# A change to a kernel

A Trainium2 kernel in Tile for eight cores. Each change is traced through the code before it is run; then its result is given, and at the end why.

## The inputs

From the reference program:

~~~python
D_MODEL = 1024
BATCH = 1
SEQ = 512
DEPTH = 1
N_META = 16
CHUNK = 128
PAD = CHUNK - N_META
RET_HEADS = 4
RET_DK = D_MODEL // RET_HEADS
RET_DV = 2 * RET_DK
SB_HEADS = D_MODEL // 64
SB_DH = 64
D_FF = -(-8 * D_MODEL // (3 * 256)) * 256
ROPE_BASE = 10000.0
NORM_EPS = 1e-6
GN_EPS = 1e-5
PROJ_SPLIT = (
    RET_HEADS * RET_DK,
    RET_HEADS * RET_DK,
    RET_HEADS * RET_DV,
    RET_HEADS * RET_DV,
    SB_HEADS * SB_DH,
    SB_HEADS * SB_DH,
    SB_HEADS * SB_DH,
    D_MODEL,
    D_MODEL,
)
PROJ_WIDTH = sum(PROJ_SPLIT)
kernel_name = "hybrid_retention_stickbreaking_block"
_drawn_inputs = setup_float32
def setup_float32(seed: int = 0) -> dict:
    key = jax.random.key(0)
    ks = jax.random.split(key, 12)
    f32 = jnp.float32
    nrm = lambda k, shape, fan: jax.random.normal(k, shape, f32) * (fan ** -0.5)
    gain = lambda k: 1.0 + 0.02 * jax.random.normal(k, (DEPTH, D_MODEL), f32)
    return {
        "x": jax.random.normal(ks[0], (BATCH, SEQ, D_MODEL), f32),
        "meta_tokens": jax.random.normal(ks[1], (N_META, D_MODEL), f32),
        "w_in": nrm(ks[2], (DEPTH, D_MODEL, PROJ_WIDTH), D_MODEL),
        "w_ret_out": nrm(ks[3], (DEPTH, RET_HEADS * RET_DV, D_MODEL), RET_HEADS * RET_DV),
        "w_sb_out": nrm(ks[4], (DEPTH, SB_HEADS * SB_DH, D_MODEL), SB_HEADS * SB_DH),
        "w_out": nrm(ks[5], (DEPTH, D_MODEL, D_MODEL), D_MODEL),
        "w_ffn_in": nrm(ks[6], (DEPTH, D_MODEL, 2 * D_FF), D_MODEL),
        "w_ffn_out": nrm(ks[7], (DEPTH, D_FF, D_MODEL), D_FF),
        "norm_mix_pre": gain(ks[8]),
        "norm_mix_post": gain(ks[9]),
        "norm_ffn_pre": gain(ks[10]),
        "norm_ffn_post": gain(ks[11]),
    }
def setup_float32(seed=0):
    import zlib
    import numpy as np
    out = dict(_drawn_inputs(seed))
    spreads = {}
    factors = {'norm_mix_post': 3.466, 'norm_ffn_pre': 3.518, 'norm_ffn_post': 4.904}
    for name, (base, spread) in spreads.items():
        noise = np.random.default_rng([zlib.crc32(name.encode()), seed]).standard_normal(out[name].shape)
        drawn = base * np.exp(spread * noise) if base else spread * noise
        out[name] = __import__('jax').numpy.asarray(drawn.astype(out[name].dtype))
    for name, factor in factors.items():
        out[name] = (out[name] * factor).astype(out[name].dtype)
    return out
def setup_inputs():
    return {k: jnp.asarray(v).astype(jnp.bfloat16) for k, v in setup_float32(0).items()}
~~~

## The kernel

This version passes the check below.

~~~python
import numpy as np
import ml_dtypes
from concourse import mybir, bass
AF = mybir.ActivationFunctionType
ALU = mybir.AluOpType
BF = mybir.dt.bfloat16
F32 = mybir.dt.float32
ALL = [list(range(8))]
NEG = -1.0e30
def input_shard_spec():
    return {}
def _tables():
    bf = ml_dtypes.bfloat16
    half = 128
    inv = 10000.0 ** (-np.arange(half, dtype=np.float64) / half)
    pos = np.concatenate([np.arange(512) + 16, np.arange(16)]).astype(np.float64)
    ang = inv[:, None] * pos[None, :]
    rot = np.concatenate([np.cos(ang), np.sin(ang)], axis=1)
    decay = np.zeros((4, 128, 1024))
    s = np.arange(128)[:, None].astype(np.float64)
    t = np.arange(512)[None, :].astype(np.float64)
    for h in range(4):
        lg = np.log1p(-(2.0 ** (-5.0 - h)))
        decay[h, :, :512] = np.where(t >= s, np.exp(lg * np.maximum(t - s, 0)), 0.0) / 16.0
        decay[h, :16, 512:] = np.exp(lg * (16 + t - s[:16])) / 16.0
    i = np.arange(128)
    ident = np.eye(128)
    tri = -(i[:, None] >= i[None, :]).astype(np.float64)
    ones = -np.ones((128, 128))
    mask = np.where(i[:, None] >= i[None, :], NEG, 0.0)
    pair = (i[:, None] % 64 == i[None, :] % 64).astype(np.float64)
    seg = lambda n: np.concatenate([np.full((n, 16), v) for v in (1, 0, 2, 0)], axis=1)
    trim = np.zeros((128, 64))
    trim[0:16, 0:16] = trim[32:48, 32:48] = tri[:16, :16]
    mats = np.concatenate([ident, tri, ones, mask, trim, -1.0 * (seg(128) == 1), -1.0 * (seg(128) == 2), np.zeros((128, 64)), pair], axis=1)
    return rot.astype(bf), decay.astype(bf), mats.astype(bf)
def kernel(tc, ins, outs):
    nc = tc.nc
    rot_np, decay_np, mats_np = _tables()
    rot_d = nc.inline_tensor(rot_np, name="rot_tab")
    decay_d = nc.inline_tensor(decay_np, name="decay_tab")
    mats_d = nc.inline_tensor(mats_np, name="mats_tab")
    pid = nc.sync.partition_id()
    head = pid // 2
    x, meta = ins["x"], ins["meta_tokens"]
    w_in = ins["w_in"]
    import contextlib
    with contextlib.ExitStack() as es:
        es.enter_context(tc.manual_schedule(engines={mybir.EngineType.PE}))
        pool = es.enter_context(tc.sbuf_pool(name="sb", bufs=1))
        ps = es.enter_context(tc.psum_pool(name="ps", bufs=8))
        tags = {"rn": "w_sq", "th": "w_sq", "u": "w_sk", "sgx": "w_sk", "sgo": "w_sv", "gown": "xm", "gall": "rsb", "ysnd": "rot", "traw": "dec", "tg": "dec", "tall": "junk2", "aall": "w_rv", "w_fo1": "w_ro", "ms_": "sqT", "mg": "skT", "uT": "graw", "xs": "t0", "h2all": "t0", "w_fo2": "w_so", "hnT": "t3", "rall": "t3",
                "w_rk": "t4", "w_fa": "t4", "w_rq": "t5", "w_fb": "t5", "r1": "t6", "tha": "t6", "r2": "t7", "sa": "t7",
                "r3": "t8", "act": "t8", "tmpp1": "ta", "tmpp3": "ta", "krc": "tb", "qrc": "tb",
                "krs": "tc", "qrs": "tc", "kraw": "td", "h1": "td", "qraw": "te", "yall": "te"}
        def T(shape, dt, name):
            return pool.tile(shape, dt, name=name, tag=tags.get(name, name))
        def P(shape=(128, 512), dt=F32):
            return ps.tile(list(shape), dt, name="bank", tag="bank")
        load = nc.sync.dma_start
        def after(ld, other):
            tc.add_manual_dep(ld.ins, other.ins.name, mybir.DependencyInfo(mybir.DependencyClass.Sync, mybir.DependencyReason.DATA), reason="load after exchange")
        mats = T([128, 7, 128], BF, "mats")
        xs = T([128, 4, 1024], BF, "xs")
        load(out=xs[:, 0, :], in_=x[0, 0:128, :])
        nc.scalar.dma_start(out=mats[:], in_=mats_d[:, :].rearrange("p (a b) -> p a b", a=7))
        for c in range(1, 4):
            load(out=xs[:, c, :], in_=x[0, 128 * c:128 * (c + 1), :])
        xm = T([48, 1024], BF, "xm")
        nc.gpsimd.memset(xm[:], 0.0)
        nc.scalar.dma_start(out=xm[0:16, :], in_=meta[:, :])
        nc.scalar.dma_start(out=xm[32:48, :], in_=meta[:, :])
        ident, tri, nones, mask = (mats[:, i, :] for i in range(4))
        trim = mats[:64, 4, 0:64]
        nonem = (mats[:, 4, 64:128], mats[:, 5, 0:64])
        gpre = T([128, 8], BF, "gpre")
        nc.scalar.dma_start(out=gpre[:], in_=ins["norm_mix_pre"][0, :].rearrange("(k p) -> p k", p=128))
        def wload(name, col0, n, mult):
            t = T([128, 8, n], BF, name)
            load(out=t[:], in_=w_in[0, :, bass.ds(mult * n + col0, n)].rearrange("(k p) c -> p k c", p=128))
            return t
        w_sq = wload("w_sq", 6144, 128, pid)
        w_sk = wload("w_sk", 7168, 128, pid)
        w_sv = wload("w_sv", 8192, 128, pid)
        w_rk = wload("w_rk", 1024, 256, head)
        w_rq = wload("w_rq", 0, 256, head)
        rot = T([128, 2, 528], BF, "rot")
        load(out=rot[:], in_=rot_d[:, :].rearrange("p (a t) -> p a t", a=2))
        w_rv = wload("w_rv", 2048, 256, pid)
        dec = T([128, 2, 512], BF, "dec")
        load(out=dec[:], in_=decay_d[bass.ds(head, 1), :, :].rearrange("o p (a t) -> p (o a) t", a=2))
        w_rg = wload("w_rg", 4096, 256, pid)
        w_ga = wload("w_ga", 9216, 128, pid)
        w_gb = wload("w_gb", 10240, 128, pid)
        xo = T([128, 512], BF, "xo")
        gmp = T([128, 512], BF, "gmp")
        gfp = T([128, 512], BF, "gfp")
        for h in range(2):
            load(out=xo[64 * h:64 * h + 64, :], in_=x[0, bass.ds(pid * 64, 64), 512 * h:512 * h + 512])
            load(out=gmp[64 * h:64 * h + 64, :], in_=ins["norm_mix_post"][0:1, 512 * h:512 * h + 512].to_broadcast([64, 512]))
            load(out=gfp[64 * h:64 * h + 64, :], in_=ins["norm_ffn_post"][0:1, 512 * h:512 * h + 512].to_broadcast([64, 512]))
        gffn = T([128, 8], BF, "gffn")
        load(out=gffn[:], in_=ins["norm_ffn_pre"][0, :].rearrange("(k p) -> p k", p=128))
        w_so = T([128, 8, 1024], BF, "w_so")
        load(out=w_so[:], in_=ins["w_sb_out"][0].rearrange("(k p) c -> p k c", p=128))
        w_ro = T([128, 16, 1024], BF, "w_ro")
        for a in range(2):
            load(out=w_ro[:, 8 * a:8 * a + 8, :], in_=ins["w_ret_out"][0, 1024 * a:1024 * a + 1024, :].rearrange("(k p) c -> p k c", p=128))
        w_o = T([128, 8, 1024], BF, "w_o")
        load(out=w_o[:], in_=ins["w_out"][0, :, :].rearrange("(k p) c -> p k c", p=128))
        nhalf = T([128, 8], F32, "nhalf")
        nc.gpsimd.memset(nhalf[:], -0.5)
        hnT = T([128, 8, 560], BF, "hnT")
        junk = T([128, 1024], BF, "junk")
        junk2 = T([128, 1024], BF, "junk2")
        gpf = T([128, 8], F32, "gpf")
        nc.vector.tensor_copy(gpf[:], gpre[:])
        ssq = T([128, 5], F32, "ssq")
        nc.gpsimd.memset(ssq[:], 1.0)
        identf = T([128, 128], F32, "identf")
        pairm = T([128, 128], F32, "pairm")
        pts = [P((128, 2, 512), BF) for _ in range(4)]
        ptm = P((128, 8, 48), BF)
        def square(eng, src, p, c):
            if eng == "a":
                nc.scalar.activation(junk[:p], src, AF.Square, accum_out=ssq[:p, c:c + 1])
            else:
                nc.vector.scalar_tensor_tensor(junk2[:p], src, 1.0, src, op0=ALU.mult, op1=ALU.mult, accum_out=ssq[:p, c:c + 1])
        for c in range(4):
            for k in range(8):
                nc.tensor.transpose(pts[k // 2][:, k % 2, 128 * c:128 * c + 128], xs[:, c, 128 * k:128 * k + 128], ident)
        for k in range(8):
            nc.tensor.transpose(ptm[:, k, :], xm[:, 128 * k:128 * k + 128], ident[:48, :48])
        square("a", xs[:, 0, :], 128, 0)
        square("d", xs[:, 1, :], 128, 1)
        square("a", xs[:, 2, :], 128, 2)
        for k in range(8):
            if k % 2 == 0:
                nc.scalar.activation(hnT[:, k, 0:512], pts[k // 2][:, k % 2, :], AF.Copy, scale=gpf[:, k:k + 1])
            else:
                nc.vector.tensor_scalar(hnT[:, k, 0:512], pts[k // 2][:, k % 2, :], gpf[:, k:k + 1], None, op0=ALU.mult)
        square("d", xs[:, 3, :], 128, 3)
        square("a", xm[:], 48, 4)
        nc.vector.tensor_tensor(hnT[:, :, 512:560], ptm[:], gpre[:].unsqueeze(2).to_broadcast([128, 8, 48]), op=ALU.mult)
        nc.gpsimd.tensor_copy(identf[:], ident)
        nc.gpsimd.tensor_copy(pairm[:], mats[:, 6, :])
        ms5 = T([128, 5], F32, "ms5")
        rs5 = T([128, 5], F32, "rs5")
        rsq = T([128, 5], F32, "rsq")
        nc.vector.tensor_scalar(ms5[:], ssq[:], 1.0 / 1024, 1e-6, op0=ALU.mult, op1=ALU.add)
        nc.gpsimd.tensor_tensor(rs5[:], ms5[:], nhalf[:, 0:5], op=ALU.pow)
        def projT(w, lo, with_meta=False):
            b = P()
            for k in range(8):
                nc.tensor.matmul(b[:], lhsT=w[:, k, lo:lo + 128], rhs=hnT[:, k, 0:512], start=k == 0, stop=k == 7)
            m = None
            if with_meta:
                m = P((128, 16))
                for k in range(8):
                    nc.tensor.matmul(m[:], lhsT=w[:, k, lo:lo + 128], rhs=hnT[:, k, 512:528], start=k == 0, stop=k == 7)
            return b, m
        def vproj(w, n, mm):
            per = 512 // n
            out = []
            for g in range(4 // per):
                b = P((128, per, n))
                for i in range(per):
                    c = g * per + i
                    for k in range(8):
                        nc.tensor.matmul(b[:, i, :], lhsT=hnT[:, k, 128 * c:128 * c + 128], rhs=w[:, k, :], start=k == 0, stop=k == 7)
                out.append(b)
            m = P((mm, n))
            for k in range(8):
                nc.tensor.matmul(m[:], lhsT=hnT[:, k, 512:512 + mm], rhs=w[:, k, :], start=k == 0, stop=k == 7)
            return out, m
        def pairproj(wa, wb):
            out = []
            for g in range(2):
                b = P((128, 4, 128))
                for i in range(4):
                    t0 = 64 * (4 * g + i)
                    for k in range(8):
                        for a, w in ((0, wa), (1, wb)):
                            nc.tensor.matmul(b[64 * a:64 * a + 64, i, :], lhsT=hnT[:, k, t0:t0 + 64], rhs=w(k), start=k == 0, stop=k == 7)
                out.append(b)
            return out
        def exchange(dst, src):
            with tc.collective(replica_groups=ALL, shared_outs=[dst[:]], sems=1) as cc:
                i = cc.remote_dma_broadcast_einops(dst[:], src[:], remote_sem=cc.sems[0], rearrange="R p S f -> S p R f")
                cc.wait_inc(cc.sems[0], i, acquire=[dst[:]])
                return cc.last_trigger
        bq, _ = projT(w_sq, 0)
        rsb = T([128, 512], F32, "rsb")
        br = P()
        bk, m = projT(w_sk, 0, True)
        for c in range(4):
            nc.tensor.matmul(br[:, 128 * c:128 * c + 128], lhsT=rs5[:, c:c + 1].to_broadcast([128, 128]), rhs=identf[:], start=True, stop=True)
        brm = P((128, 16))
        nc.tensor.matmul(brm[:], lhsT=rs5[:16, 4:5].to_broadcast([16, 128]), rhs=identf[:16, :16], start=True, stop=True)
        nc.scalar.activation(rsb[:], br[:], AF.Copy)
        rsbm = T([128, 16], F32, "rsbm")
        nc.scalar.activation(rsbm[:], brm[:], AF.Copy)
        nc.vector.tensor_tensor(rsq[:], rs5[:], rs5[:], op=ALU.mult)
        sqT = T([128, 512], BF, "sqT")
        nc.vector.scalar_tensor_tensor(sqT[:], bq[:], 0.125, rsb[:], op0=ALU.mult, op1=ALU.mult)
        skT = T([128, 512], BF, "skT")
        nc.vector.tensor_tensor(skT[:], bk[:], rsb[:], op=ALU.mult)
        skm = T([128, 64], BF, "skm")
        nc.gpsimd.memset(skm[:], 0.0)
        for h in range(2):
            nc.vector.tensor_tensor(skm[64 * h:64 * h + 64, 32 * h:32 * h + 16], m[64 * h:64 * h + 64, :], rsbm[64 * h:64 * h + 64, :], op=ALU.mult)
        sv = T([128, 5, 128], BF, "sv")
        nc.gpsimd.memset(sv[:, 0, :], 0.0)
        (bv,), m = vproj(w_sv, 128, 48)
        for c in range(4):
            nc.vector.tensor_scalar(sv[:, 1 + c, :], bv[:, c, :], rs5[:, c:c + 1], None, op0=ALU.mult)
        for h in range(2):
            nc.vector.tensor_scalar(sv[32 * h:32 * h + 16, 0, 64 * h:64 * h + 64], m[32 * h:32 * h + 16, 64 * h:64 * h + 64], rs5[32 * h:32 * h + 16, 4:5], None, op0=ALU.mult)
        def q0(j):
            return max(j - 1, 0) * 128
        def nrow(j):
            return 16 if j == 0 else 128
        banks = [[(0, 1, 0)], [(1, 1, 0)], [(0, 2, 0), (0, 4, 384)], [(1, 2, 0), (1, 4, 384)], [(0, 3, 0)], [(1, 3, 0)]]
        where = {(h, j): (i, lo) for i, bk in enumerate(banks) for h, j, lo in bk}
        wide = [512, 512, 512, 512, 256, 256]
        spaT = T([128, 14, 512], BF, "spaT")
        sp, aT = spaT[:, 0:7, :], spaT[:, 7:14, :]
        def view(t, h, j, lo, hi):
            i, c = where[h, j]
            return t[:, i, c + lo - q0(j):c + hi - q0(j)]
        def zmm(group, tiles, final):
            todo = [(t, e) for t, i in zip(tiles, group) for e in banks[i]]
            todo.sort(key=lambda te: te[1][2])
            for t, (h, j, lo) in todo:
                n = 512 - q0(j)
                k0 = 128 * (j - 1)
                nc.tensor.matmul(t[:, lo:lo + n], lhsT=skT[64 * h:64 * h + 64, k0:k0 + 128], rhs=sqT[64 * h:64 * h + 64, q0(j):512], start=lo == 0, stop=False)
            for t, (h, j, lo) in todo:
                nc.tensor.matmul(t[:, lo:lo + 128], lhsT=ident, rhs=mask, start=False, stop=final and (lo > 0 or j != 2))
        def soft(group):
            tiles = [P() for _ in group]
            zmm(group, tiles, True)
            for t, i in zip(tiles, group):
                nc.scalar.activation(sp[:, i, 0:wide[i]], t[:, 0:wide[i]], AF.Softplus)
        def zmeta(stop):
            t = P()
            nc.tensor.matmul(t[:64, :], lhsT=skm[:], rhs=sqT[:], start=True, stop=stop)
            return t
        soft((0, 1))
        soft((2, 3))
        soft((4, 5))
        t = zmeta(True)
        nc.scalar.activation(sp[:64, 6, :], t[:64, :], AF.Softplus)
        r3 = T([128, 2, 512], BF, "r3")
        r2 = T([128, 2, 512], BF, "r2")
        r1 = T([128, 2, 512], BF, "r1")
        for h in range(2):
            for dst, j, src in ((r3, 3, None), (r2, 2, r3), (r1, 1, r2)):
                a0, a1 = q0(j), q0(j) + 128
                nc.gpsimd.tensor_copy(dst[:, h, a0:a1], view(sp, h, j, a0, a1))
                other = view(sp, h, 4, 384, 512) if src is None else src[:, h, a1:512]
                nc.vector.tensor_tensor(dst[:, h, a1:512], view(sp, h, j, a1, 512), other, op=ALU.add)
        def attn(group):
            tiles = [P() for _ in group]
            zmm(group, tiles, False)
            for t, i in zip(tiles, group):
                for h, j, lo in banks[i]:
                    n = 512 - q0(j)
                    nc.tensor.matmul(t[:, lo:lo + n], lhsT=tri, rhs=sp[:, i, lo:lo + n], start=False, stop=j == 4)
                    if j < 4:
                        src, t0 = {1: (r2, 128), 2: (r3, 256), 3: (None, 384)}[j]
                        rhs = view(sp, h, 4, 384, 512) if src is None else src[:, h, t0:512]
                        nc.tensor.matmul(t[:, lo + t0 - q0(j):lo + n], lhsT=nones, rhs=rhs, start=False, stop=j != 2)
                nc.scalar.activation(aT[:, i, 0:wide[i]], t[:, 0:wide[i]], AF.Exp)
        def attn_meta():
            t = zmeta(False)
            nc.tensor.matmul(t[:64, :], lhsT=trim, rhs=sp[:64, 6, :], start=False, stop=False)
            for h in range(2):
                nc.tensor.matmul(t[:64, :], lhsT=nonem[h], rhs=r1[:, h, :], start=False, stop=h == 1)
            nc.scalar.activation(aT[:64, 6, :], t[:64, :], AF.Exp)
        kraw = T([128, 2, 528], BF, "kraw")
        qraw = T([128, 2, 512], BF, "qraw")
        def rkp(i):
            b, m = projT(w_rk, 128 * i, True)
            nc.scalar.activation(kraw[:, i, 0:512], b[:], AF.Copy)
            nc.vector.tensor_copy(kraw[:, i, 512:528], m[:])
        def rqp(i):
            b, _ = projT(w_rq, 128 * i)
            nc.scalar.activation(qraw[:, i, :], b[:], AF.Copy)
        def rotate(raw, n, name):
            tcos = T([128, 2, n], BF, name + "c")
            tsin = T([128, 2, n], BF, name + "s")
            o = T([128, 2, n], BF, name)
            nc.vector.tensor_tensor(tcos[:], raw[:], rot[:, 0:1, 0:n].to_broadcast([128, 2, n]), op=ALU.mult)
            nc.vector.tensor_tensor(tsin[:], raw[:], rot[:, 1:2, 0:n].to_broadcast([128, 2, n]), op=ALU.mult)
            nc.vector.tensor_tensor(o[:, 0, :], tcos[:, 0, :], tsin[:, 1, :], op=ALU.subtract)
            nc.vector.tensor_tensor(o[:, 1, :], tcos[:, 1, :], tsin[:, 0, :], op=ALU.add)
            return o
        rkp(0)
        rkp(1)
        attn((0, 1))
        kr = rotate(kraw, 528, "kr")
        rqp(0)
        attn((2, 3))
        rqp(1)
        attn((4, 5))
        attn_meta()
        qr = rotate(qraw, 512, "qr")
        sso = T([128, 1], F32, "sso")
        mso = T([128, 1], F32, "mso")
        rso = T([128, 1], F32, "rso")
        r2o = T([128, 1], F32, "r2o")
        rho = T([128, 1], F32, "rho")
        c4o = T([128, 1], F32, "c4o")
        nc.vector.scalar_tensor_tensor(junk2[:, 0:512], xo[:], 1.0, xo[:], op0=ALU.mult, op1=ALU.mult, accum_out=sso[:])
        bo = P((128, 1))
        nc.tensor.matmul(bo[:], lhsT=pairm[:], rhs=sso[:], start=True, stop=True)
        nc.vector.tensor_scalar(mso[:], bo[:], 1.0 / 1024, 1e-6, op0=ALU.mult, op1=ALU.add)
        nc.gpsimd.tensor_tensor(rso[:], mso[:], nhalf[:, 0:1], op=ALU.pow)
        nc.vector.tensor_tensor(r2o[:], rso[:], rso[:], op=ALU.mult)
        nc.vector.tensor_scalar(rho[:], rso[:], 0.5, None, op0=ALU.mult)
        nc.vector.tensor_scalar(c4o[:], r2o[:], 4.0, None, op0=ALU.mult)
        rv = T([128, 5, 256], BF, "rv")
        bvs, m = vproj(w_rv, 256, 16)
        for g in range(2):
            nc.vector.tensor_copy(rv[:, 1 + 2 * g:3 + 2 * g, :], bvs[g][:])
        nc.vector.tensor_copy(rv[:16, 0, :], m[:])
        yb = P()
        nc.tensor.matmul(yb[:], lhsT=sv[:64, 0, :], rhs=aT[:64, 6, :], start=True, stop=False)
        for j in (1, 2, 3, 4):
            for h in range(2):
                nc.tensor.matmul(yb[64 * h:64 * h + 64, q0(j):512], lhsT=sv[:, j, 64 * h:64 * h + 64],
                                 rhs=view(aT, h, j, q0(j), 512), start=False, stop=j == 4)
        ysT = T([128, 512], BF, "ysT")
        nc.vector.tensor_copy(ysT[:], yb[:])
        ysall = T([128, 8, 64], BF, "ysall")
        exchange(ysall, ysT[:].rearrange("p (s f) -> p s f", s=8))
        graw = T([128, 8, 128], BF, "graw")
        for g, b in enumerate(pairproj(lambda k: w_rg[:, k, 0:128], lambda k: w_rg[:, k, 128:256])):
            nc.scalar.activation(graw[:, 4 * g:4 * g + 4, :], b[:], AF.Copy)
        gall = T([128, 8, 128], BF, "gall")
        exchange(gall, graw)
        slot = {0: (0, 0), 1: (1, 0), 2: (2, 0), 4: (2, 384), 3: (3, 0)}
        sc = T([128, 4, 512], BF, "sc")
        for bk in range(4):
            bank = P()
            for j in (jj for jj in (0, 1, 2, 4, 3) if slot[jj][0] == bk):
                lo, n, r = slot[j][1], 512 - q0(j), nrow(j)
                k0 = 512 if j == 0 else 128 * (j - 1)
                for i in range(2):
                    nc.tensor.matmul(bank[:r, lo:lo + n], lhsT=kr[:, i, k0:k0 + r], rhs=qr[:, i, q0(j):512], start=i == 0, stop=i == 1)
            for j in (jj for jj in (0, 1, 2, 4, 3) if slot[jj][0] == bk):
                lo, n, r = slot[j][1], 512 - q0(j), nrow(j)
                d = dec[:16, 1, :] if j == 0 else dec[:, 0, 0:n]
                nc.vector.scalar_tensor_tensor(sc[:r, bk, lo:lo + n], bank[:r, lo:lo + n], rsq[:r, (j + 4) % 5:(j + 4) % 5 + 1], d, op0=ALU.mult, op1=ALU.mult)
        ysnd = T([128, 8, 66], F32, "ysnd")
        ysv = ysnd[:].rearrange("p s f -> p (s f)").bitcast(BF).rearrange("p (s f) -> p s f", s=8)
        for g in range(2):
            bank = P((128, 4, 128))
            for ii in range(4):
                b8 = 4 * g + ii
                last = b8 // 2 + 1
                for j in range(last + 1):
                    r = nrow(j)
                    lo = slot[j][1] + 64 * b8 - q0(j)
                    for e in range(2):
                        nc.tensor.matmul(bank[64 * e:64 * e + 64, ii, :], lhsT=sc[:r, slot[j][0], lo:lo + 64], rhs=rv[:r, j, 128 * e:128 * e + 128], start=j == 0, stop=j == last)
                st = ysnd[:, b8, 64:66]
                nc.vector.tensor_scalar(ysv[:, b8, 0:128], bank[:, ii, :], 1.0, 0.0, op0=ALU.mult, op1=ALU.add, accum_out=st[:, 0:1])
                nc.scalar.activation(junk[:, 0:128], bank[:, ii, :], AF.Square, accum_out=st[:, 1:2])
        yall = T([128, 8, 66], F32, "yall")
        yav = yall[:].rearrange("p s f -> p (s f)").bitcast(BF).rearrange("p (s f) -> p s f", s=8)
        y_sent = exchange(yall, ysnd)
        w_fa = T([128, 8, 352], BF, "w_fa")
        after(load(out=w_fa[:], in_=ins["w_ffn_in"][0, :, bass.ds(pid * 352, 352)].rearrange("(k p) c -> p k c", p=128)), y_sent)
        w_fb = T([128, 8, 352], BF, "w_fb")
        after(load(out=w_fb[:], in_=ins["w_ffn_in"][0, :, bass.ds(pid * 352 + 2816, 352)].rearrange("(k p) c -> p k c", p=128)), y_sent)
        w_fo = []
        wf = ins["w_ffn_out"][0].rearrange("(r q) c -> q r c", q=352)
        th = T([128, 8, 128], BF, "th")
        sgx = T([128, 8, 128], BF, "sgx")
        sgo = T([128, 8, 128], BF, "sgo")
        nc.scalar.activation(th[:], gall[:], AF.Tanh, scale=rho[:, 0:1])
        nc.vector.tensor_scalar(sgx[:], gall[:], r2o[:, 0:1], None, op0=ALU.mult)
        nc.vector.scalar_tensor_tensor(sgo[:], th[:], 1.0, sgx[:], op0=ALU.add, op1=ALU.mult)
        traw = T([128, 8, 128], BF, "traw")
        for g, b in enumerate(pairproj(lambda k: w_ga[:, k, :], lambda k: w_gb[:, k, :])):
            nc.scalar.activation(traw[:, 4 * g:4 * g + 4, :], b[:], AF.Copy)
        tall = T([128, 8, 128], BF, "tall")
        t_sent = exchange(tall, traw)
        gown = T([128, 2, 4, 128], BF, "gown")
        nc.scalar.dma_start(out=gown[64:128, 0], in_=tall[0:64, 4:8, :])
        nc.scalar.dma_start(out=gown[0:64, 1], in_=tall[64:128, 0:4, :])
        nc.gpsimd.tensor_copy(gown[0:64, 0], tall[0:64, 0:4, :])
        nc.gpsimd.tensor_copy(gown[64:128, 1], tall[64:128, 4:8, :])
        w_fo.append(T([128, 8, 1024], BF, "w_fo0"))
        after(load(out=w_fo[0][:], in_=wf[0:128]), t_sent)
        bst = P((128, 4, 2))
        stv = yall[:, :, 64:66]
        for q in range(2):
            nc.tensor.matmul(bst[:], lhsT=pairm[:], rhs=stv.rearrange("p (h q) f -> p q h f", q=2)[:, q], start=q == 0, stop=q == 1)
        mv = T([128, 4, 2], F32, "mv")
        m2 = T([128, 4], F32, "m2")
        var = T([128, 4], F32, "var")
        v4 = T([128, 4], F32, "v4")
        rs4 = T([128, 4], F32, "rs4")
        nc.vector.tensor_scalar(mv[:], bst[:], 1.0 / 512, None, op0=ALU.mult)
        nc.vector.tensor_tensor(m2[:], mv[:, :, 0], mv[:, :, 0], op=ALU.mult)
        nc.vector.tensor_tensor(var[:], mv[:, :, 1], m2[:], op=ALU.subtract)
        nc.vector.tensor_scalar(var[:], var[:], 0.0, None, op0=ALU.max)
        nc.vector.tensor_scalar(v4[:], var[:], c4o[:, 0:1], 4e-5, op0=ALU.mult, op1=ALU.add)
        nc.gpsimd.tensor_tensor(rs4[:], v4[:], nhalf[:, 0:4], op=ALU.pow)
        bs = P()
        for r in range(8):
            for h in range(2):
                nc.tensor.matmul(bs[64 * h:64 * h + 64, :], lhsT=ysall[:, r, :], rhs=w_so[:, r, 512 * h:512 * h + 512], start=r == 0, stop=r == 7)
        rn = T([128, 8, 128], BF, "rn")
        u = T([128, 8, 128], BF, "u")
        pt = P((128, 8, 128), BF)
        uT = T([128, 8, 128], BF, "uT")
        for h in range(4):
            nc.vector.tensor_scalar(rn[:, 2 * h:2 * h + 2, :], yav[:, 2 * h:2 * h + 2, 0:128], mv[:, h, 0:1], rs4[:, h:h + 1], op0=ALU.subtract, op1=ALU.mult)
            nc.vector.tensor_tensor(u[:, 2 * h:2 * h + 2, :], rn[:, 2 * h:2 * h + 2, :], sgo[:, 2 * h:2 * h + 2, :], op=ALU.mult)
            for r in (2 * h, 2 * h + 1):
                nc.tensor.transpose(pt[:, r, :], u[:, r, :], ident)
            if h == 1:
                nc.scalar.activation(uT[:, 0:4, :], pt[:, 0:4, :], AF.Copy)
        nc.vector.tensor_copy(uT[:, 4:8, :], pt[:, 4:8, :])
        tg = T([128, 2, 512], BF, "tg")
        nc.scalar.activation(tg[:], gown[:].rearrange("p a r f -> p a (r f)"), AF.Tanh, scale=rho[:, 0:1])
        ms_ = T([128, 512], BF, "ms_")
        nc.vector.scalar_tensor_tensor(ms_[:], tg[:, 1, :], 1.0, bs[:], op0=ALU.add, op1=ALU.mult)
        br = P()
        for k in range(16):
            for h in range(2):
                nc.tensor.matmul(br[64 * h:64 * h + 64, :], lhsT=uT[:, k // 2, 64 * (k % 2):64 * (k % 2) + 64], rhs=w_ro[:, k, 512 * h:512 * h + 512], start=k == 0, stop=k == 15)
        mr_ = T([128, 512], BF, "mr_")
        mg = T([128, 512], BF, "mg")
        nc.vector.scalar_tensor_tensor(mr_[:], tg[:, 0, :], 1.0, br[:], op0=ALU.add, op1=ALU.mult)
        nc.vector.tensor_tensor(mg[:], mr_[:], ms_[:], op=ALU.add)
        pt = P((128, 4, 128), BF)
        for j in range(4):
            nc.tensor.transpose(pt[:, j, :], mg[:, 128 * j:128 * j + 128], ident)
        mT = T([128, 4, 128], BF, "mT")
        nc.vector.tensor_copy(mT[:], pt[:])
        def pair_rstd(src, eps, tag):
            ss = T([128, 1], F32, "ss" + tag)
            ms = T([128, 1], F32, "mm" + tag)
            rs = T([128, 1], F32, "rs" + tag)
            nc.scalar.activation(junk[:, :512], src, AF.Square, accum_out=ss[:])
            b = P((128, 1))
            nc.tensor.matmul(b[:], lhsT=pairm[:], rhs=ss[:], start=True, stop=True)
            nc.vector.tensor_scalar(ms[:], b[:], 1.0 / 1024, eps, op0=ALU.mult, op1=ALU.add)
            nc.gpsimd.tensor_tensor(rs[:], ms[:], nhalf[:, 0:1], op=ALU.pow)
            return rs
        def post(src, g, resid, out, tag):
            tmp = T([128, 512], F32, "tmp" + tag)
            rs = pair_rstd(src, 4e-6, tag)
            nc.vector.scalar_tensor_tensor(tmp[:], src, rs[:, 0:1], g, op0=ALU.mult, op1=ALU.mult)
            nc.vector.tensor_tensor(out, tmp[:], resid, op=ALU.add)
        bm = P()
        for r in range(8):
            for h in range(2):
                nc.tensor.matmul(bm[64 * h:64 * h + 64, :], lhsT=mT[:, r % 4, 64 * (r // 4):64 * (r // 4) + 64], rhs=w_o[:, r, 512 * h:512 * h + 512], start=r == 0, stop=r == 7)
        h1 = T([128, 512], F32, "h1")
        post(bm[:], gmp[:], xo[:], h1[:], "p1")
        rs2 = pair_rstd(h1[:], 1e-6, "p2")
        hn2 = T([128, 512], BF, "hn2")
        nc.vector.tensor_scalar(hn2[:], h1[:], rs2[:, 0:1], None, op0=ALU.mult)
        pt = P((128, 4, 128), BF)
        for j in range(4):
            nc.tensor.transpose(pt[:, j, :], hn2[:, 128 * j:128 * j + 128], ident)
        h2T = T([128, 2, 4, 64], BF, "h2T")
        nc.vector.tensor_tensor(h2T[:].rearrange("p h j t -> p j h t"), pt[:].rearrange("p j (h t) -> p j h t", h=2),
                                gffn[:].rearrange("p (h j) -> p j h", h=2).unsqueeze(3).to_broadcast([128, 4, 2, 64]), op=ALU.mult)
        h2all = T([128, 8, 8, 64], BF, "h2all")
        with tc.collective(replica_groups=ALL, shared_outs=[h2all[:]], sems=1) as cc:
            i = cc.remote_dma_broadcast_einops(h2all[:], h2T[:].rearrange("p h j t -> p (h j) t"), remote_sem=cc.sems[0], repeat="R p k f -> S p R k f")
            cc.wait_inc(cc.sems[0], i, acquire=[h2all[:]])
            h2_sent = cc.last_trigger
        w_fo.append(T([128, 8, 1024], BF, "w_fo1"))
        after(load(out=w_fo[1][:], in_=wf[128:256]), h2_sent)
        w_fo.append(T([128, 8, 1024], BF, "w_fo2"))
        after(load(out=w_fo[2][:96], in_=wf[256:352]), h2_sent)
        act = T([128, 3, 512], BF, "act")
        tha = T([128, 3, 512], BF, "tha")
        sa = T([128, 3, 512], BF, "sa")
        nc.gpsimd.memset(act[96:128, 2, :], 0.0)
        for b3 in range(3):
            n = 128 if b3 < 2 else 96
            ba = P()
            bb = P()
            for w, b in ((w_fa, ba), (w_fb, bb)):
                for k in range(8):
                    nc.tensor.matmul(b[:n, :], lhsT=w[:, k, 128 * b3:128 * b3 + n], rhs=h2all[:, :, k, :], start=k == 0, stop=k == 7)
            nc.scalar.activation(tha[:n, b3, :], ba[:n, :], AF.Tanh, scale=0.5)
            nc.vector.scalar_tensor_tensor(sa[:n, b3, :], tha[:n, b3, :], 1.0, ba[:n, :], op0=ALU.add, op1=ALU.mult)
            nc.vector.tensor_tensor(act[:n, b3, :], sa[:n, b3, :], bb[:n, :], op=ALU.mult)
        aall = T([128, 8, 3, 64], BF, "aall")
        with tc.collective(replica_groups=ALL, shared_outs=[aall[:]], sems=1) as cc:
            i = cc.remote_dma_broadcast_einops(aall[:], act[:].rearrange("p b (s f) -> p b s f", s=8), remote_sem=cc.sems[0], rearrange="R p b S f -> S p R b f")
            cc.wait_inc(cc.sems[0], i, acquire=[aall[:]])
        bf_ = P()
        for b3 in range(3):
            n = 128 if b3 < 2 else 96
            for r in range(8):
                for h in range(2):
                    nc.tensor.matmul(bf_[64 * h:64 * h + 64, :], lhsT=aall[:n, r, b3, :], rhs=w_fo[b3][:n, r, 512 * h:512 * h + 512],
                                     start=r == 0 and b3 == 0, stop=r == 7 and b3 == 2)
        res = T([128, 512], BF, "res")
        post(bf_[:], gfp[:], h1[:], res[:], "p3")
        rall = T([128, 8, 512], BF, "rall")
        with tc.collective(replica_groups=ALL, shared_outs=[rall[:]], sems=1) as cc:
            i = cc.remote_dma_broadcast_einops(rall[:], res[:], remote_sem=cc.sems[0], repeat="R p f -> S p R f")
            cc.wait_inc(cc.sems[0], i, acquire=[rall[:]])
        ov = outs[0][0].rearrange("(r t) (h c) -> h t r c", t=64, h=2)
        for h in range(2):
            (nc.sync if h == 0 else nc.scalar).dma_start(out=ov[h], in_=rall[64 * h:64 * h + 64, :, :])
~~~

## The check

Each version is built for the chip and then run in the instruction-level simulator with its race detector on. The run must end, and the outputs must be finite and agree with the reference within bounds. A version can fail by a data race, a semaphore race, a deadlock, NaN or inf, wrong values, a read of memory that it has not written, or a refusal by the build. The simulator fills memory that was never written with NaN and refuses most reads of bytes that still belong to an earlier tile. Tile gives a tile its slot at its first write; tiles of one tag take their slots in the order in which the code first writes them, while other ready work may be reordered; a deadlock over slots is found when the kernel is built. The race detector takes semaphore waits and drains, with what follows from them, as order. Queue order serves between TensorE's matmuls and transposes, except in the row-tile case below; on another engine it does not order a compute instruction's write after an earlier compute instruction's read, whatever the distance. It also counts as data races, when nothing orders them, two engines on one PSUM bank and 32-partition quadrant, reads included; two matmuls from different row tiles of one tiling mode into one bank and quadrant; and two Pool instructions in which different Q7 cores both read or both write the same 16 partitions, the cores being counted from each operand's start partition. A wait on an engine's compute instruction covers its earlier compute instructions. Most reads of SBUF or PSUM bytes last written under another tensor's name are refused, padding included.

## Change 1, to the kernel above

~~~diff
--- before.py
+++ after.py
@@ -46,7 +46,7 @@
     w_in = ins["w_in"]
     import contextlib
     with contextlib.ExitStack() as es:
-        es.enter_context(tc.manual_schedule(engines={mybir.EngineType.PE}))
+        es.enter_context(tc.manual_schedule(engines={mybir.EngineType.PE, mybir.EngineType.Activation, mybir.EngineType.DVE, mybir.EngineType.Pool}))
         pool = es.enter_context(tc.sbuf_pool(name="sb", bufs=1))
         ps = es.enter_context(tc.psum_pool(name="ps", bufs=8))
         tags = {"rn": "w_sq", "th": "w_sq", "u": "w_sk", "sgx": "w_sk", "sgo": "w_sv", "gown": "xm", "gall": "rsb", "ysnd": "rot", "traw": "dec", "tg": "dec", "tall": "junk2", "aall": "w_rv", "w_fo1": "w_ro", "ms_": "sqT", "mg": "skT", "uT": "graw", "xs": "t0", "h2all": "t0", "w_fo2": "w_so", "hnT": "t3", "rall": "t3",
@@ -115,6 +115,9 @@
         junk2 = T([128, 1024], BF, "junk2")
         gpf = T([128, 8], F32, "gpf")
         nc.vector.tensor_copy(gpf[:], gpre[:])
+        tiny = T([128, 1], F32, "tiny")
+        nc.gpsimd.memset(tiny[:], 0.0)
+        nc.scalar.activation(tiny[:], tiny[:], AF.Softplus)
         ssq = T([128, 5], F32, "ssq")
         nc.gpsimd.memset(ssq[:], 1.0)
         identf = T([128, 128], F32, "identf")
@@ -184,11 +187,17 @@
                             nc.tensor.matmul(b[64 * a:64 * a + 64, i, :], lhsT=hnT[:, k, t0:t0 + 64], rhs=w(k), start=k == 0, stop=k == 7)
                 out.append(b)
             return out
-        def exchange(dst, src):
-            with tc.collective(replica_groups=ALL, shared_outs=[dst[:]], sems=1) as cc:
-                i = cc.remote_dma_broadcast_einops(dst[:], src[:], remote_sem=cc.sems[0], rearrange="R p S f -> S p R f")
-                cc.wait_inc(cc.sems[0], i, acquire=[dst[:]])
-                return cc.last_trigger
+        def exchange(cc, n, dst, src, **pattern):
+            i = cc.remote_dma_broadcast_einops(dst[:], src, remote_sem=cc.sems[n], **pattern)
+            cc.wait_inc(cc.sems[n], i, acquire=[dst[:]])
+            return cc.last_trigger
+        A2A = dict(rearrange="R p S f -> S p R f")
+        ysall = T([128, 8, 64], BF, "ysall")
+        gall = T([128, 8, 128], BF, "gall")
+        yall = T([128, 8, 66], F32, "yall")
+        tall = T([128, 8, 128], BF, "tall")
+        cm1 = tc.collective(replica_groups=ALL, shared_outs=[ysall[:], gall[:], yall[:], tall[:]], sems=4)
+        cc1 = cm1.__enter__()
         bq, _ = projT(w_sq, 0)
         rsb = T([128, 512], F32, "rsb")
         br = P()
@@ -251,13 +260,14 @@
         soft((4, 5))
         t = zmeta(True)
         nc.scalar.activation(sp[:64, 6, :], t[:64, :], AF.Softplus)
+        nc.scalar.activation(tiny[:], tiny[:], AF.Exp)
         r3 = T([128, 2, 512], BF, "r3")
         r2 = T([128, 2, 512], BF, "r2")
         r1 = T([128, 2, 512], BF, "r1")
         for h in range(2):
             for dst, j, src in ((r3, 3, None), (r2, 2, r3), (r1, 1, r2)):
                 a0, a1 = q0(j), q0(j) + 128
-                nc.gpsimd.tensor_copy(dst[:, h, a0:a1], view(sp, h, j, a0, a1))
+                nc.vector.tensor_copy(dst[:, h, a0:a1], view(sp, h, j, a0, a1))
                 other = view(sp, h, 4, 384, 512) if src is None else src[:, h, a1:512]
                 nc.vector.tensor_tensor(dst[:, h, a1:512], view(sp, h, j, a1, 512), other, op=ALU.add)
         def attn(group):
@@ -333,13 +343,14 @@
                                  rhs=view(aT, h, j, q0(j), 512), start=False, stop=j == 4)
         ysT = T([128, 512], BF, "ysT")
         nc.vector.tensor_copy(ysT[:], yb[:])
-        ysall = T([128, 8, 64], BF, "ysall")
-        exchange(ysall, ysT[:].rearrange("p (s f) -> p s f", s=8))
+        exchange(cc1, 0, ysall, ysT[:].rearrange("p (s f) -> p s f", s=8), **A2A)
         graw = T([128, 8, 128], BF, "graw")
         for g, b in enumerate(pairproj(lambda k: w_rg[:, k, 0:128], lambda k: w_rg[:, k, 128:256])):
             nc.scalar.activation(graw[:, 4 * g:4 * g + 4, :], b[:], AF.Copy)
-        gall = T([128, 8, 128], BF, "gall")
-        exchange(gall, graw)
+        exchange(cc1, 1, gall, graw[:], **A2A)
+        th = T([128, 8, 128], BF, "th")
+        sgx = T([128, 8, 128], BF, "sgx")
+        sgo = T([128, 8, 128], BF, "sgo")
         slot = {0: (0, 0), 1: (1, 0), 2: (2, 0), 4: (2, 384), 3: (3, 0)}
         sc = T([128, 4, 512], BF, "sc")
         for bk in range(4):
@@ -355,44 +366,40 @@
                 nc.vector.scalar_tensor_tensor(sc[:r, bk, lo:lo + n], bank[:r, lo:lo + n], rsq[:r, (j + 4) % 5:(j + 4) % 5 + 1], d, op0=ALU.mult, op1=ALU.mult)
         ysnd = T([128, 8, 66], F32, "ysnd")
         ysv = ysnd[:].rearrange("p s f -> p (s f)").bitcast(BF).rearrange("p (s f) -> p s f", s=8)
-        for g in range(2):
-            bank = P((128, 4, 128))
-            for ii in range(4):
-                b8 = 4 * g + ii
+        for g in range(4):
+            bank = P((128, 2, 128))
+            for ii in range(2):
+                b8 = 2 * g + ii
                 last = b8 // 2 + 1
                 for j in range(last + 1):
                     r = nrow(j)
                     lo = slot[j][1] + 64 * b8 - q0(j)
                     for e in range(2):
                         nc.tensor.matmul(bank[64 * e:64 * e + 64, ii, :], lhsT=sc[:r, slot[j][0], lo:lo + 64], rhs=rv[:r, j, 128 * e:128 * e + 128], start=j == 0, stop=j == last)
+            for ii in range(2):
+                b8 = 2 * g + ii
                 st = ysnd[:, b8, 64:66]
                 nc.vector.tensor_scalar(ysv[:, b8, 0:128], bank[:, ii, :], 1.0, 0.0, op0=ALU.mult, op1=ALU.add, accum_out=st[:, 0:1])
                 nc.scalar.activation(junk[:, 0:128], bank[:, ii, :], AF.Square, accum_out=st[:, 1:2])
-        yall = T([128, 8, 66], F32, "yall")
         yav = yall[:].rearrange("p s f -> p (s f)").bitcast(BF).rearrange("p (s f) -> p s f", s=8)
-        y_sent = exchange(yall, ysnd)
+        y_sent = exchange(cc1, 2, yall, ysnd[:], **A2A)
         w_fa = T([128, 8, 352], BF, "w_fa")
         after(load(out=w_fa[:], in_=ins["w_ffn_in"][0, :, bass.ds(pid * 352, 352)].rearrange("(k p) c -> p k c", p=128)), y_sent)
         w_fb = T([128, 8, 352], BF, "w_fb")
         after(load(out=w_fb[:], in_=ins["w_ffn_in"][0, :, bass.ds(pid * 352 + 2816, 352)].rearrange("(k p) c -> p k c", p=128)), y_sent)
         w_fo = []
         wf = ins["w_ffn_out"][0].rearrange("(r q) c -> q r c", q=352)
-        th = T([128, 8, 128], BF, "th")
-        sgx = T([128, 8, 128], BF, "sgx")
-        sgo = T([128, 8, 128], BF, "sgo")
         nc.scalar.activation(th[:], gall[:], AF.Tanh, scale=rho[:, 0:1])
         nc.vector.tensor_scalar(sgx[:], gall[:], r2o[:, 0:1], None, op0=ALU.mult)
         nc.vector.scalar_tensor_tensor(sgo[:], th[:], 1.0, sgx[:], op0=ALU.add, op1=ALU.mult)
         traw = T([128, 8, 128], BF, "traw")
         for g, b in enumerate(pairproj(lambda k: w_ga[:, k, :], lambda k: w_gb[:, k, :])):
             nc.scalar.activation(traw[:, 4 * g:4 * g + 4, :], b[:], AF.Copy)
-        tall = T([128, 8, 128], BF, "tall")
-        t_sent = exchange(tall, traw)
+        t_sent = exchange(cc1, 3, tall, traw[:], **A2A)
+        cm1.__exit__(None, None, None)
         gown = T([128, 2, 4, 128], BF, "gown")
-        nc.scalar.dma_start(out=gown[64:128, 0], in_=tall[0:64, 4:8, :])
-        nc.scalar.dma_start(out=gown[0:64, 1], in_=tall[64:128, 0:4, :])
-        nc.gpsimd.tensor_copy(gown[0:64, 0], tall[0:64, 0:4, :])
-        nc.gpsimd.tensor_copy(gown[64:128, 1], tall[64:128, 4:8, :])
+        load(out=gown[64:128, 0], in_=tall[0:64, 4:8, :])
+        load(out=gown[0:64, 1], in_=tall[64:128, 0:4, :])
         w_fo.append(T([128, 8, 1024], BF, "w_fo0"))
         after(load(out=w_fo[0][:], in_=wf[0:128]), t_sent)
         bst = P((128, 4, 2))
@@ -410,6 +417,13 @@
         nc.vector.tensor_scalar(var[:], var[:], 0.0, None, op0=ALU.max)
         nc.vector.tensor_scalar(v4[:], var[:], c4o[:, 0:1], 4e-5, op0=ALU.mult, op1=ALU.add)
         nc.gpsimd.tensor_tensor(rs4[:], v4[:], nhalf[:, 0:4], op=ALU.pow)
+        nc.gpsimd.tensor_copy(gown[0:64, 0], tall[0:64, 0:4, :])
+        nc.gpsimd.tensor_copy(gown[64:128, 1], tall[64:128, 4:8, :])
+        h2all = T([128, 8, 8, 64], BF, "h2all")
+        aall = T([128, 8, 3, 64], BF, "aall")
+        rall = T([128, 8, 512], BF, "rall")
+        cm2 = tc.collective(replica_groups=ALL, shared_outs=[h2all[:], aall[:], rall[:]], sems=3)
+        cc2 = cm2.__enter__()
         bs = P()
         for r in range(8):
             for h in range(2):
@@ -473,11 +487,7 @@
         h2T = T([128, 2, 4, 64], BF, "h2T")
         nc.vector.tensor_tensor(h2T[:].rearrange("p h j t -> p j h t"), pt[:].rearrange("p j (h t) -> p j h t", h=2),
                                 gffn[:].rearrange("p (h j) -> p j h", h=2).unsqueeze(3).to_broadcast([128, 4, 2, 64]), op=ALU.mult)
-        h2all = T([128, 8, 8, 64], BF, "h2all")
-        with tc.collective(replica_groups=ALL, shared_outs=[h2all[:]], sems=1) as cc:
-            i = cc.remote_dma_broadcast_einops(h2all[:], h2T[:].rearrange("p h j t -> p (h j) t"), remote_sem=cc.sems[0], repeat="R p k f -> S p R k f")
-            cc.wait_inc(cc.sems[0], i, acquire=[h2all[:]])
-            h2_sent = cc.last_trigger
+        h2_sent = exchange(cc2, 0, h2all, h2T[:].rearrange("p h j t -> p (h j) t"), repeat="R p k f -> S p R k f")
         w_fo.append(T([128, 8, 1024], BF, "w_fo1"))
         after(load(out=w_fo[1][:], in_=wf[128:256]), h2_sent)
         w_fo.append(T([128, 8, 1024], BF, "w_fo2"))
@@ -496,10 +506,7 @@
             nc.scalar.activation(tha[:n, b3, :], ba[:n, :], AF.Tanh, scale=0.5)
             nc.vector.scalar_tensor_tensor(sa[:n, b3, :], tha[:n, b3, :], 1.0, ba[:n, :], op0=ALU.add, op1=ALU.mult)
             nc.vector.tensor_tensor(act[:n, b3, :], sa[:n, b3, :], bb[:n, :], op=ALU.mult)
-        aall = T([128, 8, 3, 64], BF, "aall")
-        with tc.collective(replica_groups=ALL, shared_outs=[aall[:]], sems=1) as cc:
-            i = cc.remote_dma_broadcast_einops(aall[:], act[:].rearrange("p b (s f) -> p b s f", s=8), remote_sem=cc.sems[0], rearrange="R p b S f -> S p R b f")
-            cc.wait_inc(cc.sems[0], i, acquire=[aall[:]])
+        exchange(cc2, 1, aall, act[:].rearrange("p b (s f) -> p b s f", s=8), rearrange="R p b S f -> S p R b f")
         bf_ = P()
         for b3 in range(3):
             n = 128 if b3 < 2 else 96
@@ -509,10 +516,8 @@
                                      start=r == 0 and b3 == 0, stop=r == 7 and b3 == 2)
         res = T([128, 512], BF, "res")
         post(bf_[:], gfp[:], h1[:], res[:], "p3")
-        rall = T([128, 8, 512], BF, "rall")
-        with tc.collective(replica_groups=ALL, shared_outs=[rall[:]], sems=1) as cc:
-            i = cc.remote_dma_broadcast_einops(rall[:], res[:], remote_sem=cc.sems[0], repeat="R p f -> S p R f")
-            cc.wait_inc(cc.sems[0], i, acquire=[rall[:]])
+        exchange(cc2, 2, rall, res[:], repeat="R p f -> S p R f")
+        cm2.__exit__(None, None, None)
         ov = outs[0][0].rearrange("(r t) (h c) -> h t r c", t=64, h=2)
         for h in range(2):
             (nc.sync if h == 0 else nc.scalar).dma_start(out=ov[h], in_=rall[64 * h:64 * h + 64, :, :])
~~~

### Trace

1. Hunks in order.
 - `manual_schedule` grows from PE to PE, Activation, DVE and Pool, so four queues follow code order.
 - `tiny` [128,1] F32 is added, with a Pool memset, an Act Softplus and later an Act Exp.
 - `exchange` takes an open collective and a semaphore index. `ysall`, `gall`, `yall`, `tall` are created early and `cm1` is entered before `bq, _ = projT(w_sq, 0)` with four semaphores.
 - The three r-copies per head move from Pool to DVE.
 - The first two exchanges use `cc1` indices 0 and 1. The `tile()` calls of `th`, `sgx`, `sgo` move up.
 - The retention output uses four banks of (128,2,128) instead of two of (128,4,128).
 - The y and t exchanges use indices 2 and 3, then `cm1` exits. The `gown` DMAs move from the Act queue to SP; the Pool `gown` copies move below `rs4`.
 - `cm2` is entered there with `h2all`, `aall`, `rall` and three semaphores; it exits after the last exchange.

2. `tiny`: `nc.gpsimd.memset(tiny[:], 0.0)` writes all 128 partitions before the Act Softplus reads them. Its value is ln 2, then Exp gives 2. Both are finite and nothing else reads them. Immediates and an SBUF in-place operand are legal on ScalarE. The tag is its own. This closes on the memset.

3. r-copies: could a DVE copy be illegal or misordered? `nc.vector.tensor_copy(dst[:, h, a0:a1], view(sp, h, j, a0, a1))` is SBUF to SBUF. For j=3 it covers columns 256:384 and the add covers 384:512; for j=2, 128:256 and 256:512 from `r3`; for j=1, 0:128 and 128:512 from `r2`. All of 0:512 of `r1` is written. The two `tensor_tensor` inputs start at partition 0. The Trainium skill says a same-engine read after write is not covered by DRAIN on VectorE, but these are tile accesses whose waits Tile emits. It closes.

4. Retention output banks: g=0 has b8=0,1 and `last`=1; g=1 has b8=2,3 and `last`=2; g=3 has b8=6,7 and `last`=4. Each bank holds 2×128×4 = 1024 bytes. For j=4, `lo` is 384+64·b8−384, so 384 and 448 at b8=6,7, in range of `sc[:, 2, :]`. Accumulation per (e, ii) opens with j=0 and closes before the next ii in that quadrant pair, so a later `start` clears bits only of finished groups. All matmuls of a bank now precede its readers. DVE and Act then read the same bank; Tile serializes same-bank pairs of two engines. It closes.

5. Semaphores: `cc1` indices 0 to 3 and `cc2` indices 0 to 2 are each used by one broadcast and one `wait_inc`. No index repeats, so no wait is met by another exchange's increments. `exchange(cc2, 0, ...)` still passes `repeat`, and the activation exchange still passes `R p b S f -> S p R b f`; the shapes are unchanged.

6. `th`, `sgx`, `sgo`: only their `tile()` calls move. The first writes stay after `gall` arrives, with `th` before `rn` on tag `w_sq` and `sgx` before `u` on `w_sk`. Nothing changes there.

7. `gown`: four writes cover both 64-row halves for both planes. The SP DMAs read `tall` after the exchange acquires it. The Pool copies use equal start partitions for input and output, on 0:64 and then 64:128, so between these two copies no two cores share a 16-partition group. It closes.

8. `cm1` and tags. Which slots do its four outputs need, and who else uses them after the entry? The tags dict gives `"gall": "rsb"`, `"yall": "te"`, `"tall": "junk2"`, with `bufs=1`; `ysall` has its own slot.
 - `rsb` is first written by `nc.scalar.activation(rsb[:], br[:], AF.Copy)`, which stands after `cm1.__enter__()`.
 - `qraw`, also on `te`, is first written in `rqp(0)`, far below the entry.
 - `junk2` is written by the squares before the entry, but again by the `sso` instruction on DVE after it.
 In the old code each collective was entered only after these uses: the `gall` one after `skT`, the `yall` one after `qr`, the `tall` one after `sso`.

9. What does the entry need? Peers write directly into these outputs, so a core must announce that its buffers are free, and a collective carries ready signals for which peers wait. `shared_outs` is handed over at the entry, so a ready signal that covers the list needs the four slots from that point in the code.
 - `gall` would come before `rsb` on the one `rsb` slot. `rsb` then waits for `gall` to be released, after `th` and `sgx` read it.
 - `gall` is filled from `graw`, from PE matmuls that stand after `zmm` in manual PE order.
 - `zmm` needs `sqT`, and `sqT` reads `rsb[:]`. The cycle is `rsb`, `sqT`, `zmm`, `graw`, `gall`, `rsb`.

10. The same holds for `te`: `yall` before `qraw`, while `yall` needs `ysnd`, scores, `qr`, and `qr` reads `qraw`. For `junk2`, the claim of `tall` waits for the `sso` instruction. If the ready signal sits on a manually ordered queue such as Pool, `memset(skm[:], 0.0)` stands behind it, DVE's own writes of `skm` and `zmeta` on PE need that memset, and DVE and PE stop before `sso`. Where the builder places the ready signal is not in the printed lines. If it were placed at the first broadcast, `rsb` and `junk2` would already be free and `qraw` consumed.

11. `cm2` for comparison: `xs` (slot of `h2all`) is last read by the squares and transposes, `w_rv` (slot of `aall`) by `vproj`, and `hnT` (slot of `rall`) by the `w_ga` projections. All stand before the entry, so no cycle arises there.

12. Weighing: data order, PSUM accumulation, initialization and values close. The exposed place is the early `cm1` with `gall`, `yall` and `tall` on slots that `rsb`, `qraw` and `junk2` still need. The forecast is a slot deadlock found at the build, with the reservation that the claim at entry is inferred from `shared_outs`.

Verdict before the run: it deadlocks (chance of passing: 32 in 100).

### Result

The version deadlocked.

~~~text
concourse.bass_interp.DeadlockException: Deadlock detected!
Tile tall_240 (needed by I-242, InstRemoteDMABroadcastHostgenTriggerAnt from kernel.py::200) is waiting for a slot of tag 'junk2' of pool 'sb' (bufs=1); all of that tag's slots are held by junk2_161.
If the tiles on a line above must be live at the same time, raise bufs= for their tag or give some of them another tag.
Core 0, ins I-243, InstRegisterAlu from kernel.py::200 deadlocked waiting for instruction I-242, InstRemoteDMABroadcastHostgenTriggerAnt from kernel.py::200 to start in instruction I-243
Core 0, ins I-279, InstActivation from kernel.py::209 deadlocked waiting for instruction I-242, InstRemoteDMABroadcastHostgenTriggerAnt from kernel.py::200 to start in instruction I-279
Core 0, ins I-281, InstActivation from kernel.py::211 deadlocked waiting for instruction I-279, InstActivation from kernel.py::209 to start in instruction I-281
Core 0, ins I-284, InstTensorScalarPtr from kernel.py::214 deadlocked waiting for instruction I-279, InstActivation from kernel.py::209 to complete in instruction I-284
Core 0, ins I-286, InstTensorTensor from kernel.py::216 deadlocked waiting for instruction I-279, InstActivation from kernel.py::209 to complete in instruction I-286
Core 0, ins I-286, InstTensorTensor from kernel.py::216 deadlocked waiting for instruction I-284, InstTensorScalarPtr from kernel.py::214 to start in instruction I-286
Core 0, ins I-288, InstMemset from kernel.py::218 deadlocked waiting for instruction I-243, InstRegisterAlu from kernel.py::200 to start in instruction I-288
Core 0, ins I-289, InstTensorTensor from kernel.py::220 deadlocked waiting for instruction I-288, InstMemset from kernel.py::218 to complete in instruction I-289
Core 0, ins I-289, InstTensorTensor from kernel.py::220 deadlocked waiting for instruction I-281, InstActivation from kernel.py::211 to complete in instruction I-289
Core 0, ins I-289, InstTensorTensor from kernels/t
~~~

## Trying a fix

Steps 8 to 10 found this. I-242 at line 200 needs `tall_240` while `junk2_161` holds `junk2`; I-288 waits behind I-243. An early entry needs free slots: `gall` takes spent `xs`'s, `tall` takes `xm`'s, `gown` takes `rsb`'s; `yall` gets its own, paid for by moving `tmpp1` and `tmpp3` to `te`.

~~~diff
--- before.py
+++ after.py
@@ -50,8 +50,8 @@
         pool = es.enter_context(tc.sbuf_pool(name="sb", bufs=1))
         ps = es.enter_context(tc.psum_pool(name="ps", bufs=8))
-        tags = {"rn": "w_sq", "th": "w_sq", "u": "w_sk", "sgx": "w_sk", "sgo": "w_sv", "gown": "xm", "gall": "rsb", "ysnd": "rot", "traw": "dec", "tg": "dec", "tall": "junk2", "aall": "w_rv", "w_fo1": "w_ro", "ms_": "sqT", "mg": "skT", "uT": "graw", "xs": "t0", "h2all": "t0", "w_fo2": "w_so", "hnT": "t3", "rall": "t3",
+        tags = {"rn": "w_sq", "th": "w_sq", "u": "w_sk", "sgx": "w_sk", "sgo": "w_sv", "gown": "rsb", "gall": "t0", "ysnd": "rot", "traw": "dec", "tg": "dec", "tall": "xm", "aall": "w_rv", "w_fo1": "w_ro", "ms_": "sqT", "mg": "skT", "uT": "graw", "xs": "t0", "h2all": "t0", "w_fo2": "w_so", "hnT": "t3", "rall": "t3",
                 "w_rk": "t4", "w_fa": "t4", "w_rq": "t5", "w_fb": "t5", "r1": "t6", "tha": "t6", "r2": "t7", "sa": "t7",
-                "r3": "t8", "act": "t8", "tmpp1": "ta", "tmpp3": "ta", "krc": "tb", "qrc": "tb",
-                "krs": "tc", "qrs": "tc", "kraw": "td", "h1": "td", "qraw": "te", "yall": "te"}
+                "r3": "t8", "act": "t8", "tmpp1": "te", "tmpp3": "te", "krc": "tb", "qrc": "tb",
+                "krs": "tc", "qrs": "tc", "kraw": "td", "h1": "td", "qraw": "te"}
         def T(shape, dt, name):
             return pool.tile(shape, dt, name=name, tag=tags.get(name, name))
~~~

`xs` and `xm` are last read by the squares and transposes, all before the entry, so its trigger waits for nothing behind it. `gall` is read by `th` and `sgx` before `cm2` claims `t0` for `h2all`; `rsb` is spent before `gown`. Space: `yall` adds 2112 bytes, dropping `ta` saves 2048 and `te` shrinks by 64, net zero. The remaining risk is another fault in the four manual queues that this deadlock hid. Chance of passing: 79 in 100.

The patched version passed the check.

The run confirms that the early entry builds once its three claimed slots are spent or `yall`'s own; it was the simulator's check, not a chip. The patch cures the fault and keeps the whole change. It adds a wait: `h2all` must now also wait for `th` and `sgx` to read `gall`. By the code, entering `cm1` below the `sso` group would be another mend; it was not run. No run tested one retagging alone, so none is proven needed.

## Why change 1 failed

The rule that decides comes from the message: a collective's first trigger needs slots for all its shared outputs, not only for the one that it sends first. Before the change each collective had a single output and was entered in the code after the last use of that output's slot by the earlier tile, so the shared tags with `bufs=1` did no harm.

On a chip. The build stops while the instructions are being ordered, so no program exists and nothing reaches a chip.

The trace in hindsight. Steps 8 to 10 decided it. The pair in the message is step 10's, with the `skm` memset held on Pool as traced. Step 9's tag is in the message too: I-279, the first write of `rsb`, waits for I-242 to start, and I-284, the write of `sqT`, waits for I-279.

Steps 9 and 10 left open when the slots are claimed and where the ready signal sits; the result settles both: at the first trigger, I-242, which line 200, the entry of `cm1`, emits, with Pool held behind it. Step 11's finding for `aall` and `rall` holds in the patched version as it stands; `h2all` now follows `gall` on `t0`, whose readers also stand before the entry of `cm2`.

To carry over. When several collectives are merged into one entered earlier, check for each shared output that the tag's previous tile can reach its last use without waiting for the entry's trigger, which is sure when that use stands before the entry. Check also that no tile of the tag first written after the entry is needed before that output has been filled and read. Engines in manual order make such a wait more likely, since all that stands behind the trigger on its queue waits too.
